# A change to a kernel

A Trainium2 kernel in Tile. Each change is traced through the code before it is run; then its result is given, and at the end why.

## The inputs

From the reference program:

~~~python
D_MODEL = 1024
BATCH = 1
SEQ = 512
DEPTH = 1
EPS = 1e-6
POOL_WINDOWS = (2, 4, 8, 16)
POOL_GROUP = D_MODEL // 8
POOL_WIDTH = len(POOL_WINDOWS) * POOL_GROUP
DIL_PAIRS = ((128, 1), (512, 4), (2048, 16))
DIL_HEADS_PER_GROUP = 4
DIL_HEADS = len(DIL_PAIRS) * DIL_HEADS_PER_GROUP
DIL_HEAD_DIM = 64
DIL_QKV_WIDTH = DIL_HEADS * DIL_HEAD_DIM
DIL_OUT_WIDTH = DIL_HEADS_PER_GROUP * DIL_HEAD_DIM
REL_BUCKETS = 32
REL_MAX_DIST = 2048
SB_HEADS = 4
SB_HEAD_DIM = 128
SB_WIDTH = SB_HEADS * SB_HEAD_DIM
SB_BLOCK = 128
S5_WIDTH = D_MODEL // 2
S5_CH = 16
S5_GROUPS = S5_WIDTH // S5_CH
S5_STATE = 64
FFN_HIDDEN = ((8 * D_MODEL + 3 * 256 - 1) // (3 * 256)) * 256
N_BRANCHES = 4
IN_WIDTH = POOL_WIDTH + 3 * DIL_QKV_WIDTH + 3 * SB_WIDTH + S5_WIDTH
BRANCH_WIDTHS = (POOL_WIDTH, DIL_OUT_WIDTH, SB_WIDTH, S5_WIDTH)
BRANCH_WIDTH = sum(BRANCH_WIDTHS)
kernel_name = 'hybrid_gated_mixer_trunk'
~~~

The reference program's inputs, by name, type and shape:

~~~text
x: float32 [1, 512, 1024]
attn_norm_g: float32 [1, 1024]
w_in: float32 [1, 1024, 4864]
pool_w: float32 [1, 4, 128, 128]
pool_scale: float32 [1, 512]
rel_bias: float32 [32, 12]
s5_a_re: float32 [1, 32, 64]
s5_a_im: float32 [1, 32, 64]
s5_log_dt: float32 [1, 32]
s5_b_re: float32 [1, 32, 64, 16]
s5_b_im: float32 [1, 32, 64, 16]
s5_c_re: float32 [1, 32, 16, 64]
s5_c_im: float32 [1, 32, 16, 64]
s5_d: float32 [1, 512]
s5_w_glu: float32 [1, 512, 1024]
w_branch: float32 [1, 1792, 1024]
w_gate: float32 [1, 4, 1024, 1024]
w_out: float32 [1, 1024, 1024]
ffn_norm_g: float32 [1, 1024]
w_up: float32 [1, 1024, 5632]
w_down: float32 [1, 2816, 1024]
final_norm_g: float32 [1024]
~~~

## The kernel

This version passes the check below. Parts that the changes do not touch are left out, as marked.

~~~python
import math
from contextlib import ExitStack
import numpy as np
import concourse.bass as bass
import concourse.tile as tile
from concourse import mybir
from concourse._compat import with_exitstack
F32 = mybir.dt.float32
F32R = mybir.dt.float32r
I32 = mybir.dt.int32
AF = mybir.ActivationFunctionType
ALU = mybir.AluOpType
AX = mybir.AxisListType
PSUM = bass.MemoryType.PSUM
DRAM = bass.MemoryType.DRAM
P = 128
T = 512
D = 1024
KT = D // P
EPS = 1e-6
FFN = 2816
NH = FFN // P
POOL_WINDOWS = (2, 4, 8, 16)
REL_BUCKETS = 32
REL_MAX_DIST = 2048
BIAS_L = (383, 255, 255)
BIAS_N = sum(BIAS_L) + 1
TWO_PI = 2.0 * math.pi
C1 = 6.28125
C2 = TWO_PI - C1
MAGIC = 12582912.0
LN2_HI = 0.693359375
LN2_LO = math.log(2.0) - LN2_HI
PI_F = 3.1415925
CST_ID = 0
CST_UP = 128
CST_LOW = 256
CST_M = 384
CST_CNT = 512
CST_W = CST_CNT + 64
N_SLOTS = 61
N_RAW = 2
N_PM = 3
S5_RATE = 0.9
SB_RATE = 1.0
MAX_LAG = 4.0
H_WAIT = 4
SB_T = 2
SB_O = 2
DIL_O = 1
N_WARM = 8
N_HALVED = 2
BC_AT = 7
PREP = (0, 1, 2, 2, 1, 1)
N_PLAIN = 7
W0_PIECES = {0: 1, 1: 3, 4: 2, 6: 2}
S5_PAR = 48
S5_W = S5_PAR + 4 * 256
class _Paced:
    def __init__(self, eng, note):
        self._eng = eng
        self._note = note
    def __getattr__(self, name):
        f = getattr(self._eng, name)
        def call(out, *args, **kw):
            n = 1
            for d in out.shape[1:]:
                n *= d
            slow = name in ("matmul", "transpose") and args[-1].dtype == F32
            self._note(n * (4 if slow else 1))
            return f(out, *args, **kw)
        return call
def _advance(clock, key, cost):
    clock[key] = cost + (clock[key] if key == "pe" else max(clock[key], clock["pe"]))
@with_exitstack
def hybrid_trunk(ctx: ExitStack, tc: tile.TileContext, a: dict, out: bass.AP):
    nc = tc.nc
    G, SY = nc.gpsimd, nc.sync
    clock = {"pe": 0.0, "v": 0.0, "a": 0.0}
    V = _Paced(nc.vector, lambda n: _advance(clock, "v", 0.09 + 1.04e-3 * n))
    A = _Paced(nc.scalar, lambda n: _advance(clock, "a", 0.20 + 0.83e-3 * n))
    PE = _Paced(nc.tensor, lambda n: _advance(clock, "pe", max(0.42e-3 * n, 0.1)))
    ctx.enter_context(tc.manual_schedule())
    gp = ctx.enter_context(tc.tile_pool(name="consts", bufs=1))
    sp = ctx.enter_context(tc.tile_pool(name="slots", bufs=N_SLOTS))
    wp = ctx.enter_context(tc.tile_pool(name="weights", bufs=2))
    sm = ctx.enter_context(tc.tile_pool(name="small", bufs=1))
    pm = ctx.enter_context(tc.tile_pool(name="pmain", bufs=N_PM, space=PSUM))
    pa = ctx.enter_context(tc.tile_pool(name="pside", bufs=8 - N_PM, space=PSUM))
    dp = ctx.enter_context(tc.tile_pool(name="scratch", bufs=1, space=DRAM))
    mixers = ExitStack()
    cp = mixers.enter_context(tc.tile_pool(name="mixer_consts", bufs=1))
    extra = [None]
    uid = [0]
    def nm_(nm):
        uid[0] += 1
        return f"{nm}_{uid[0]}"
    def slot(nm):
        return sp.tile([P, T], F32, tag="s", name=nm_(nm))
    def small(shape, nm, dt=F32):
        n = nm_(nm)
        return cp.tile(shape, dt, tag=n, name=n)
    def main_ps(nm):
        return pm.tile([P, T], F32, tag="mm", name=nm_("m_" + nm))
    def side_ps(nm):
        return pa.tile([P, T], F32, tag="at", name=nm_("s_" + nm))
    def r_(t):
        return t.bitcast(F32R)
    def split(src, nm, mk=None):
        mk = mk or slot
        hi = mk(nm + "h")
        lo = mk(nm + "l")
        A.copy(r_(hi), src)
        V.tensor_tensor(r_(lo), src, hi, ALU.subtract)
        return r_(hi), r_(lo)
    specs = (
        [("w_in", 17 + c, 2048) for c in range(2)]
        + [("w_in", 2 + 3 * w + g, 2048) for g in range(3) for w in range(3)]
        + [("w_in", i, 2048) for i in (11, 13, 15, 0, 1, 12, 14, 16)]
        + [("w_g0", n, 1536) for n in range(8)]
        + [("w_g1", n, 1280) for n in range(8)]
# ... lines 122 to 126 left out
    for part in range(2):
        specs += [
            ("w_up", j, 2048) if j < N_PLAIN else ("w_ups", j - N_PLAIN, 2048)
            for j in range(NH // 2 * part, NH // 2 * (part + 1))
        ]
        specs += [("w_down", 8 * part + n, 1408) for n in range(8)]
    class Chunk:
        def h(self, k, c, w, nw):
            o = k * nw + c
            return self.hi[:, o : o + w]
        def l(self, k, c, w, nw):
            o = k * nw + c
            return self.lo[:, o : o + w]
    loaded, ready = [], []
    used = [0]
    def load_next(pieces=1):
        key, i, n = specs[len(loaded)]
        raw = wp.tile([P, 2048], F32, tag="raw", name=nm_("raw"), bufs=N_RAW)
        for s in range(pieces):
            sl = slice(s * n // pieces, (s + 1) * n // pieces)
            SY.dma_start(raw[:, sl], a[key][i][:, sl])
        loaded.append((raw, n))
    ext = {}
    def split_steps():
# ... lines 151 to 153 left out
        ch.hi = wp.tile([P, 2048], F32R, tag="hi", name=nm_("hi"))
        ch.lo = wp.tile([P, 2048], F32R, tag="lo", name=nm_("lo"))
        ready.append(ch)
        def cut(hi, lo, c0, c1):
            def hi_():
                A.copy(hi[:, c0:c1], raw[:, c0:c1])
            def lo_():
                V.tensor_tensor(lo[:, c0:c1], raw[:, c0:c1], hi[:, c0:c1].bitcast(F32), ALU.subtract)
            return hi_, lo_
        if not halved:
# ... lines 164 to 168 left out
        def sums():
            V.tensor_tensor(q[:, 1::2], q[:, 3:4].to_broadcast([P, 2, 512]), q[:, 0:2][:, ::-1], ALU.add)
            V.tensor_tensor(q[:, 0], q[:, 0], q[:, 1], ALU.add)
        def sum4():
            V.tensor_tensor(q[:, 2], q[:, 2], q[:, 0], ALU.add)
# ... lines 174 to 191 left out
    def emit(steps, *names):
        for n in names:
            for f in steps.pop(n, ()):
                f()
    def flush(steps):
        for n in ("ha", "la", "sum", "ha2", "la2", "sum4", "hb", "lb", "hc", "lc", "ld"):
            emit(steps, n)
    def open_chunk():
        c = used[0]
        used[0] += 1
        while len(loaded) < min(len(ready) + N_RAW, len(specs)):
            load_next()
        steps = {}
        if len(ready) < min(c + 2, len(specs)):
            steps = split_steps()
        return ready[c], steps
    def split_next(pieces=2):
        raw, n = loaded[len(ready)]
        ch = Chunk()
        ch.hi = wp.tile([P, 2048], F32R, tag="hi", name=nm_("hi"))
        ch.lo = wp.tile([P, 2048], F32R, tag="lo", name=nm_("lo"))
        ready.append(ch)
        for s in range(pieces):
            sl = slice(s * n // pieces, (s + 1) * n // pieces)
            A.copy(ch.hi[:, sl], raw[:, sl])
            V.tensor_tensor(ch.lo[:, sl], raw[:, sl], ch.hi[:, sl].bitcast(F32), ALU.subtract)
    def next_chunk():
        c = used[0]
        used[0] += 1
        while len(loaded) < min(len(ready) + N_RAW, len(specs)):
            load_next()
        while len(ready) < min(c + 2, len(specs)):
            if specs[len(ready)][0] == "w_ups":
                flush(split_steps())
            else:
                split_next()
        return ready[c]
    def mm3(ps, ch, c, nw, acts, k0=0):
        n = len(acts)
        for k, (ah, al) in enumerate(acts):
            wh, wl = ch.h(k0 + k, c, P, nw), ch.l(k0 + k, c, P, nw)
            PE.matmul(ps, wh, ah, start=k == 0, stop=False)
            PE.matmul(ps, wh, al, start=False, stop=False)
            PE.matmul(ps, wl, ah, start=False, stop=k == n - 1)
    active = []
    def start(gen, rate=1.0):
        active.append([gen, 0, rate, 0.0])
        return active[-1]
# ... lines 240 to 245 left out
            if e[1] > 0:
                e[1] -= 1
                continue
            if max(clock["v"], clock["a"]) - clock["pe"] > MAX_LAG and not force:
                continue
            try:
                w = next(e[0])
                e[1] = (w or 1) - 1
            except StopIteration:
                active.remove(e)
    def finish(e):
        while e in active:
            tick(True)
    ones = gp.tile([P, P], F32, name="ones")
    G.memset(ones, 1.0)
    warm = gp.tile([P, 1], F32, name="warm")
    A.activation(warm, ones[:, 0:1], AF.Square)
    ps = side_ps("warm")
    for _ in range(N_WARM):
        nc.tensor.matmul(ps[:, 0:P], ones, ones, start=True, stop=True)
    cols = gp.tile([P, 32], F32, name="cols")
    xr = []
    raw0 = wp.tile([P, 2048], F32, tag="raw", name=nm_("raw"), bufs=N_RAW)
    loaded.append((raw0, 2048))
    for kt in range(KT):
        t = slot("x")
        SY.dma_start(t, a["x"][kt])
        if kt == 0:
            SY.dma_start(cols, a["cols"])
        xr.append(t)
        if kt in W0_PIECES:
            sl = slice(256 * kt, 256 * (kt + W0_PIECES[kt]))
            SY.dma_start(raw0[:, sl], a["w_in"][specs[0][1]][:, sl])
    load_next(2)
    cst = gp.tile([P, CST_W], F32, name="cst")
    SY.dma_start(cst, a["cst"])
    ident = cst[:, CST_ID : CST_ID + P]
    epsc = gp.tile([P, 1], F32, name="epsc")
    G.memset(epsc, EPS)
    zcol = cp.tile([P, 1], F32, name="zcol")
    G.memset(zcol, 0.0)
    halfpi = cp.tile([P, 1], F32, name="halfpi")
    G.memset(halfpi, math.pi / 2)
    relb = cp.tile([33, 12], F32, name="relb")
    G.memset(relb[32:33], -1e30)
    SY.dma_start(relb[0:32], a["rel"])
    parts = []
    for lo_ in (0, 512):
        w = min(T, BIAS_N - lo_)
        oh = slot("oh")
        SY.dma_start(oh[0:33, :w], a["oh"][:, lo_ : lo_ + w])
        parts.append((lo_, w, oh))
    load_next()
    def g1(kt):
        return cols[:, kt : kt + 1]
    def g2(kt):
        return cols[:, 8 + kt : 9 + kt]
    def g3(kt):
        return cols[:, 16 + kt : 17 + kt]
    def sumsq_add(acc, src):
        sq = slot("sq")
        A.activation(sq, src, AF.Square)
        if acc is None:
            return sq
        V.tensor_tensor(acc, acc, sq, ALU.add)
        return acc
    def inv_rms(ps, n):
        def s_(nm):
            return gp.tile([P, n], F32, name=nm_(nm))
        ms = s_("ms")
        V.tensor_scalar(ms, ps, 1.0 / D, EPS, ALU.mult, ALU.add)
        rt = s_("rt")
        A.activation(rt, ps, AF.Sqrt, scale=1.0 / D, bias=epsc)
        r0 = s_("r0")
        V.reciprocal(r0, rt)
        t = s_("nt")
        V.tensor_tensor(t, r0, r0, ALU.mult)
        V.scalar_tensor_tensor(t, t, -0.5, ms, ALU.mult, ALU.mult)
        r = s_("rr")
        V.scalar_tensor_tensor(r, t, 1.5, r0, ALU.add, ALU.mult)
        return r
    def diags(r, nm):
        o = []
        for b in range(4):
            dg = sm.tile([P, P], F32, tag="dg", name=nm_("dg"), bufs=4)
            V.tensor_scalar(dg, ident, r[:, b : b + 1], None, ALU.mult)
            o.append(dg)
        return o
    def bcast_rows(dgs, rb):
        ps = side_ps("bc")
        for b in range(4):
            PE.matmul(ps[:, b * P : (b + 1) * P], ones, dgs[b], start=True, stop=True)
        A.copy(rb, ps)
    def ssq_mm(acc):
        ps = side_ps("ssq")
        for b in range(4):
            PE.matmul(ps[:, b : b + 1], acc[:, b * P : (b + 1) * P], ones[:, 0:1], start=True, stop=True)
        return ps
    xg = []
    ch0 = Chunk()
    ch0.hi = wp.tile([P, 2048], F32R, tag="hi", name=nm_("hi"))
    ch0.lo = wp.tile([P, 2048], F32R, tag="lo", name=nm_("lo"))
    ready.append(ch0)
    for kt in range(KT):
        hi, lo = slot("xh"), slot("xl")
        A.activation(r_(hi), xr[kt], AF.Copy, scale=g1(kt))
        V.scalar_tensor_tensor(r_(lo), xr[kt], g1(kt), hi, ALU.mult, ALU.subtract)
        xg.append((r_(hi), r_(lo)))
        if kt in W0_PIECES:
            sl = slice(256 * kt, 256 * (kt + W0_PIECES[kt]))
            A.copy(ch0.hi[:, sl], raw0[:, sl])
            V.tensor_tensor(ch0.lo[:, sl], raw0[:, sl], ch0.hi[:, sl].bitcast(F32), ALU.subtract)
    rb = cp.tile([P, T], F32, name="rb")
    rb8 = slot("rb8")
    env = {}
    bias_d = dp.tile([12, BIAS_N], F32, name="bias_d")
    bias = {}
    def bias_tables():
        rh, rl = split(relb, "rel", lambda nm: small([33, 12], nm))
        ohs = []
        for lo_, w, oh in parts:
            ohr = slot("ohr")
            A.copy(r_(ohr[0:33, :w]), oh[0:33, :w])
            ohs.append(ohr)
        yield 2
        bvs = []
        for (lo_, w, oh), ohr in zip(parts, ohs):
            ps = side_ps("bias")
            PE.matmul(ps[0:12, :w], rh, r_(ohr[0:33, :w]), start=True, stop=False)
            PE.matmul(ps[0:12, :w], rl, r_(ohr[0:33, :w]), start=False, stop=True)
            bv = slot("biasv")
            A.copy(bv[0:12, :w], ps[0:12, :w])
            bvs.append(bv)
        yield
        for (lo_, w, oh), bv in zip(parts, bvs):
            SY.dma_start(bias_d[:, lo_ : lo_ + w], bv[0:12, :w])
        yield
        off = 0
        for g in range(3):
            w = 256 if g == 0 else 128
            for h in range(4):
                if h * w % T == 0:
                    bt = slot("bias")
                bias[g, h] = bt[:, h * w % T : h * w % T + w]
                src = bias_d[4 * g + h]
                SY.dma_start(bias[g, h], bass.AP(src.tensor, src.offset + off, [[1, P], [1, w]]))
            off += BIAS_L[g]
    s5 = cp.tile([P, S5_W], F32, name="s5p")
    are, aim, ldt = s5[:, 0:16], s5[:, 16:32], s5[:, 32:48]
    def s5mat(i):
        return s5[:, S5_PAR + 256 * i : S5_PAR + 256 * (i + 1)].rearrange("p (r c) -> p r c", c=16)
    b_re, b_im, c_re, c_im = (s5mat(i) for i in range(4))
    def reduce_angle(x, shape):
        k = small(shape, "k")
        V.tensor_scalar(k, x, 1.0 / TWO_PI, MAGIC, ALU.mult, ALU.add)
        V.tensor_scalar(k, k, MAGIC, None, ALU.subtract)
        V.scalar_tensor_tensor(x, k, -C1, x, ALU.mult, ALU.add)
        V.scalar_tensor_tensor(x, k, -C2, x, ALU.mult, ALU.add)
        V.tensor_scalar(x, x, PI_F, -PI_F, ALU.min, ALU.max)
    def precise_exp(x, shape):
        V.tensor_scalar(x, x, -87.0, 88.0, ALU.max, ALU.min)
        k = small(shape, "ek")
        V.tensor_scalar(k, x, 1.0 / math.log(2.0), MAGIC, ALU.mult, ALU.add)
        V.tensor_scalar(k, k, MAGIC, None, ALU.subtract)
        r = small(shape, "er")
        V.scalar_tensor_tensor(r, k, -LN2_HI, x, ALU.mult, ALU.add)
        V.scalar_tensor_tensor(r, k, -LN2_LO, r, ALU.mult, ALU.add)
        acc = small(shape, "ea")
        V.tensor_scalar(acc, r, 1.0 / math.factorial(8), None, ALU.mult)
        for n in range(7, 0, -1):
            V.scalar_tensor_tensor(acc, acc, 1.0 / math.factorial(n), r, ALU.add, ALU.mult)
        p2 = small(shape, "e2", I32)
        V.tensor_scalar(p2, k, 127.0, 8388608.0, ALU.add, ALU.mult)
        res = small(shape, "ex")
        V.scalar_tensor_tensor(res, acc, 1.0, p2.bitcast(F32), ALU.add, ALU.mult)
        return res
    mrow = cst[:, CST_M : CST_M + P]
    def blocks(t):
        return t.rearrange("p (r g j c) -> p r g j c", r=4, g=2, j=4)
    us_d = dp.tile([4 * P, T], F32, name="us_d")
    y_d = [dp.tile([P, T], F32, name=f"y_d{q}") for q in range(4)]
    ys5 = []
    pw_b = [cp.tile([P, T], F32, name=f"pw_b{i}") for i in range(2)]
    pw_c = [cp.tile([P, T], F32, name=f"pw_c{i}") for i in range(2)]
    mt = cp.tile([P, T], F32, name="mt")
    s_re = cp.tile([P, T], F32, name="s_re")
    s_im = cp.tile([P, T], F32, name="s_im")
    cw_re = cp.tile([P, 4, 32], F32, name="cw_re")
    cw_im = cp.tile([P, 4, 32], F32, name="cw_im")
    for t in (*pw_b, *pw_c, mt, s_re, s_im, cw_re, cw_im):
        G.memset(t, 0.0)
    def s5_gen():
        SY.dma_start(s5, a["s5"])
        yield 2
        dtt = precise_exp(ldt, [P, 16])
        lr = small([P, 64], "lr")
        V.tensor_tensor(lr[:, 0:16], are, dtt, ALU.mult)
        th = small([P, 16], "th")
        V.tensor_tensor(th, aim, dtt, ALU.mult)
        for n in range(1, 4):
            V.tensor_scalar(lr[:, 16 * n : 16 * n + 16], lr[:, 0:16], float(n + 1), None, ALU.mult)
        yield
        mag = precise_exp(lr, [P, 64])
        yield
        reduce_angle(th, [P, 16])
        ang = small([P, 64], "ang")
        for n in range(4):
            V.tensor_scalar(ang[:, 16 * n : 16 * n + 16], th, float(n + 1), None, ALU.mult)
        reduce_angle(ang, [P, 64])
        sn = small([P, 64], "sn")
        A.activation(sn, ang, AF.Sin)
        hs = small([P, 64], "hs")
        A.activation(hs, ang, AF.Sin, scale=0.5)
        yield
        cs = small([P, 64], "cs")
# ... lines 461 to 473 left out
        V.tensor_scalar(phi_h, phi, MAGIC / 8192.0, None, ALU.add)
        V.tensor_scalar(phi_h, phi_h, MAGIC / 8192.0, None, ALU.subtract)
        phi_l = small([P, 16], "phl")
        V.tensor_tensor(phi_l, phi, phi_h, ALU.subtract)
        phi_k = small([P, 16], "phk")
        V.tensor_scalar(phi_k, phi_h, 1.0 / TWO_PI, None, ALU.mult)
# ... lines 480 to 498 left out
        V.tensor_tensor(d2, nr, aim, ALU.mult)
        V.tensor_tensor(cf_im, cf_im, d2, ALU.subtract)
        V.tensor_tensor(cf_im, cf_im, den, ALU.mult)
        yield
        def bc16(t):
            return t.unsqueeze(2).to_broadcast([P, 16, 16])
# ... lines 505 to 508 left out
        V.tensor_tensor(tb, b_im, bc16(cf_im), ALU.mult)
        V.tensor_tensor(bb_re, bb_re, tb, ALU.subtract)
        V.tensor_tensor(bb_im, b_im, bc16(cf_re), ALU.mult)
        V.tensor_tensor(tb, b_re, bc16(cf_im), ALU.mult)
        V.tensor_tensor(bb_im, bb_im, tb, ALU.add)
        yield
        def powers(x_re, x_im, q, n0, neg_im):
            rs = slice(4 * q, 4 * q + 4)
            t1, t2 = slot("t1"), slot("t2")
            def v4(t, i):
                return t[:, 256 * i : 256 * i + 256].rearrange("p (r j c) -> p r j c", r=4, j=4)
            def xb(x):
                return x[:, rs].unsqueeze(2).to_broadcast([P, 4, 4, 16])
            def pb(w):
                return w[:, n0 : n0 + 4, rs].rearrange("p n r -> p r n").unsqueeze(3).to_broadcast([P, 4, 4, 16])
            o_re, o_im = (pw_c if neg_im else pw_b)
            for i, (x, w) in enumerate(((x_re, pw_re), (x_im, pw_im))):
                V.tensor_tensor(v4(t1, i), xb(x), pb(w), ALU.mult)
            for i, (x, w) in enumerate(((x_re, pw_im), (x_im, pw_re))):
                V.tensor_tensor(v4(t2, i), xb(x), pb(w), ALU.mult)
            for g in range(2):
                ps_ = slice(64 * g, 64 * g + 64)
                V.tensor_tensor(blocks(o_re)[ps_, :, g], v4(t1, 0)[ps_], v4(t1, 1)[ps_], ALU.subtract)
                if neg_im:
                    V.scalar_tensor_tensor(
                        blocks(o_im)[ps_, :, g], v4(t2, 0)[ps_], -1.0, v4(t2, 1)[ps_], ALU.mult, ALU.subtract
                    )
                else:
                    V.tensor_tensor(blocks(o_im)[ps_, :, g], v4(t2, 0)[ps_], v4(t2, 1)[ps_], ALU.add)
            return o_re, o_im
        yts = []
        for q in range(4):
            up = slot("up")
            for g in range(2):
                for jr in range(4):
                    base = (g * 4 + jr) * 16
                    SY.dma_start(
                        up[base : base + 16].rearrange("p (r m) -> p r m", r=4),
                        us_d[q * P : (q + 1) * P].rearrange("(r g c) (j m) -> g j c r m", r=4, g=2, j=4)[g, 3 - jr],
                    )
            bp = powers(bb_re, bb_im, q, 0, False)
            A.copy(cw_re[:, :, 0:16], c_re[:, 4 * q : 4 * q + 4])
            A.activation(cw_im[:, :, 0:16], c_im[:, 4 * q : 4 * q + 4], AF.Copy, scale=-1.0)
            yield
            at = []
            for src in bp:
                ps = side_ps("tr")
                for r in range(4):
                    PE.transpose(ps[:, r * P : (r + 1) * P], src[:, r * P : (r + 1) * P], ident)
                t = slot("at")
                A.copy(t, ps)
                at.append(t)
            psk = side_ps("psk")
            for i, cw in enumerate((cw_re, cw_im)):
                for r in range(4):
                    o = psk[32 * r : 32 * r + 32, 0:P]
                    PE.matmul(o, cw[:, r], bp[i][:, r * P : (r + 1) * P], start=i == 0, stop=i == 1)
            kq = cp.tile([P, P], F32, tag="kq", name=nm_("kq"))
            A.copy(kq, psk[:, 0:P])
            yield
            psk = side_ps("psk")
            PE.transpose(psk[:, 0:P], kq, ident)
            kk = small([P, 4, 16], "kk")
            A.copy(kk, psk[:, 0:P].rearrange("p (r c) -> p r c", r=4)[:, :, 0:16])
            k_d = dp.tile([P, 64], F32, name=f"k_d{q}")
# ... lines 574 to 622 left out
            def v3(t):
                return t.rearrange("p (r m) -> p r m", r=4)
# ... lines 625 to 667 left out
    def perm_out(t, g):
        if g == 0:
            return t
        if g == 1:
            return t.rearrange("p (r l) -> p l r", r=4)
        return t.rearrange("p (b l a) -> p l b a", b=4, a=4)
    def perm_in(t, g):
        if g == 0:
            return t
        if g == 1:
            return t.rearrange("p (l r) -> p l r", r=4)
        return t.rearrange("p (l b a) -> p l b a", b=4, a=4)
    dq, dk, dv, vfs = [], [], [], []
    stats = [cp.tile([P, 4, 2, 4], F32, name=f"stat{g}") for g in range(3)]
    nat = [stats[0]] + [cp.tile([P, 4, 2, 4], F32, name=f"nat{g}") for g in (1, 2)]
    nmx = cp.tile([P, 3, 4, 4], F32, name="nmx")
    stat_d = [dp.tile([T, 8], F32, name=f"stat_d{g}") for g in range(3)]
    f_d = [dp.tile([T, 4], F32, name=f"f_d{g}") for g in range(3)]
    probs = {}
    ydil = []
    def move(d, t, g, store):
        if g < 2:
            v = d.rearrange("(b p) e -> p b e", b=4) if g == 0 else d.rearrange("(p b) e -> p b e", b=4)
            pairs = [(v, t)]
        else:
            v = d.rearrange("(l b a) e -> a l b e", b=4, a=4)
            pairs = [(v[i], t[i::4]) for i in range(4)]
        for x, y in pairs:
            if store:
                SY.dma_start(x, y)
            else:
                SY.dma_start(y, x)
    def dil_score(g, hp, bl):
        tq, tk = dq[2 * g + hp], dk[2 * g + hp]
        ps = [side_ps("sc") for _ in range(2)]
# ... lines 703 to 732 left out
    def v_gen(g):
        vt = [slot("v"), slot("v")]
        for hb in range(2):
            ps = side_ps("vt")
            for bb in range(2):
                b = 2 * hb + bb
                for n in range(2):
                    o = bb * 256 + n * P
                    PE.transpose(ps[:, o : o + P], vfs[2 * g - 2 + n][:, b * P : (b + 1) * P], ident)
            A.copy(vt[hb], ps)
        dv.append(vt)
        yield
    def dil_gen():
# ... lines 746 to 788 left out
        for s in range(len(units) + 1 + DIL_O):
            if s > DIL_O and (s - DIL_O) % 2 == 0:
# ... lines 791 to 806 left out
                if g == 0:
                    yt[hp] = slot("ydil")
                    A.copy(yt[hp], po)
                else:
                    V.tensor_tensor(perm_in(yt[hp], g), perm_out(po, g), perm_in(yt[hp], g), ALU.add)
                if g == 2:
                    ydil.append(split(yt[hp], "yd"))
            if 1 <= s <= len(units):
# ... lines 815 to 817 left out
                for st in {id(probs[g, h, b][0]): probs[g, h, b][0] for b in range(4)}.values():
                    tot = sum(probs[g, h, b][3] for b in range(4) if probs[g, h, b][0] is st)
                    pt = side_ps("pt")
                    for c in range(tot // P):
                        PE.transpose(pt[:, c * P : (c + 1) * P], st[:, c * P : (c + 1) * P], ident)
                    wt = slot("wt")
                    A.copy(wt[:, :tot], pt[:, :tot])
                    wts[h, g][id(st)] = wt
            if s < len(units):
# ... lines 827 to 837 left out
    def sb_gen():
        units = [(h, b) for h in range(4) for b in range(4)]
        bes, wts, pos = {}, {}, {}
        for s in range(len(units) + SB_T + SB_O):
            if s >= SB_T + SB_O:
                u = s - SB_T - SB_O
                h, b = units[u]
                if b == 0:
                    pos[h] = side_ps("sbo")
                for c in range(b + 1):
                    PE.matmul(
# ... lines 849 to 856 left out
            if SB_T <= s < len(units) + SB_T:
                u = s - SB_T
                h, b = units[u]
                n = (b + 1) * P
                pt = side_ps("wt")
                for c in range(b + 1):
                    PE.transpose(pt[:, c * P : (c + 1) * P], bes[u][:, c * P : (c + 1) * P], ident)
                wts[u] = slot("wt")
                A.copy(wts[u][:, :n], pt[:, :n])
            if s < len(units):
                h, b = units[s]
                n = (b + 1) * P
                dg = slice(b * P, n)
                ps = side_ps("z")
                PE.matmul(ps[:, :n], sq[h][:, dg], sk[h][:, :n], start=True, stop=True)
                be, om = slot("be"), slot("om")
                bes[s] = be
                A.activation(om[:, :n], ps[:, :n], AF.Sigmoid, scale=-z_scale)
                A.activation(be[:, :n], ps[:, :n], AF.Sigmoid, scale=z_scale)
                V.tensor_tensor(om[:, dg], om[:, dg], m_up, ALU.max)
                V.tensor_tensor(be[:, dg], be[:, dg], m_low, ALU.mult)
# ... lines 878 to 882 left out
    def pool_load():
        pw = slot("pw")
        SY.dma_start(pw, a["pool_w"])
        yield 2
        pwt.append(split(pw, "pw"))
    def pool_gen(g, u):
# ... lines 889 to 900 left out
        p_ = slot("p")
        V.scalar_tensor_tensor(p_[:, 16:], s[:, 16:], 1.0 / w, u[:, 16:], ALU.mult, ALU.subtract)
        V.tensor_tensor(s[:, :16], s[:, :16], cst[:, CST_CNT + 16 * g : CST_CNT + 16 * g + 16], ALU.mult)
        V.tensor_tensor(p_[:, :16], s[:, :16], u[:, :16], ALU.subtract)
        ph, pl = split(p_, "p")
        yield 2
        pwh, pwl = pwt[0]
        ps = side_ps("pw")
        wsl = slice(g * P, (g + 1) * P)
        PE.matmul(ps, pwh[:, wsl], ph, start=True, stop=False)
        PE.matmul(ps, pwh[:, wsl], pl, start=False, stop=False)
        PE.matmul(ps, pwl[:, wsl], ph, start=False, stop=True)
        hi, lo = slot("yph"), slot("ypl")
        A.activation(r_(hi), ps, AF.Copy, scale=cols[:, 24 + g : 25 + g])
        V.scalar_tensor_tensor(r_(lo), ps, cols[:, 24 + g : 25 + g], hi, ALU.mult, ALU.subtract)
        ypool[g] = (r_(hi), r_(lo))
    start(bias_tables())
    start(pool_load())
    e_s5 = start(s5_gen(), S5_RATE)
    def evac_u5(ps, f):
        u = slot("us")
        V.tensor_tensor(
            u.rearrange("p (j m) -> p m j", j=4),
            ps.rearrange("p (m j) -> p m j", j=4),
            rb.rearrange("p (m j) -> p m j", j=4),
            ALU.mult,
        )
        SY.dma_start(us_d[f * P : (f + 1) * P], u)
    pss = [side_ps("u5"), side_ps("u5"), main_ps("u5"), main_ps("u5")]
    used[0] = 1
    for k, (ah, al) in enumerate(xg):
        for n in range(2):
            wh, wl = ch0.h(k, n * P, P, 256), ch0.l(k, n * P, P, 256)
            PE.matmul(pss[n], wh, ah, start=k == 0, stop=False)
            PE.matmul(pss[n], wh, al, start=False, stop=False)
            PE.matmul(pss[n], wl, ah, start=False, stop=k == KT - 1)
    acc = None
    for kt in range(KT):
        acc = sumsq_add(acc, xr[kt])
        if kt == 1:
            split_next()
    ch = next_chunk()
    mm3(pss[2], ch, 0, 256, xg)
    rc = inv_rms(ssq_mm(acc)[:, 0:4], 4)
    dgs = diags(rc, "r1")
    mm3(pss[3], ch, P, 256, xg)
    bcast_rows(dgs, rb)
    V.tensor_scalar(rb8, rb, 0.125, None, ALU.mult)
    for n in range(4):
        evac_u5(pss[n], n)
    tick()
    tick()
    def act_stationary(ps, ch, tk):
        for k, (ah, al) in enumerate(xg):
            PE.matmul(ps[:, 0:256], ah[:, tk], ch.h(k, 0, 256, 256), start=k == 0, stop=False)
            PE.matmul(ps[:, 0:256], al[:, tk], ch.h(k, 0, 256, 256), start=False, stop=False)
            PE.matmul(ps[:, 0:256], ah[:, tk], ch.l(k, 0, 256, 256), start=False, stop=k == KT - 1)
    e_dil = start(dil_gen())
    for g in range(3):
        for lst, scale in ((dq, rb8), (dk, rb)):
            ch = next_chunk()
            for n in range(2):
                ps = main_ps("qk")
                mm3(ps, ch, n * P, 256, xg)
                t = slot("qk")
                V.tensor_tensor(perm_out(t, g), perm_in(ps, g), perm_in(scale, g), ALU.mult)
                lst.append(t)
                tick()
        ch = next_chunk()
        if g == 0:
            vt = [slot("v"), slot("v")]
            for b in range(4):
                ps = main_ps("v")
                act_stationary(ps, ch, slice(b * P, (b + 1) * P))
                A.activation(
                    vt[b // 2][:, (b % 2) * 256 : (b % 2) * 256 + 256],
                    ps[:, 0:256],
                    AF.Copy,
                    scale=rc[:, b : b + 1],
                )
                if b % 2:
                    tick()
            dv.append(vt)
        else:
            for n in range(2):
                ps = main_ps("v")
# ... lines 987 to 993 left out
    def sb_qk(c):
        for lst in (sq, sk):
            ch = next_chunk()
            for n in range(2):
                ps = main_ps("sqk")
                mm3(ps, ch, n * P, 256, xg)
                t = slot("sqk")
                V.tensor_tensor(t, ps, rb, ALU.mult)
                lst.append(t)
                tick()
    def sb_v(c):
        ch = next_chunk()
        vt = [slot("sv"), slot("sv")]
        for b in range(4):
            ps = main_ps("sv")
            act_stationary(ps, ch, slice(b * P, (b + 1) * P))
            A.activation(
                vt[b // 2][:, (b % 2) * 256 : (b % 2) * 256 + 256], ps[:, 0:256], AF.Copy, scale=rc[:, b : b + 1]
            )
            if b % 2:
                tick()
        sv.append(vt)
    e_pool = []
    def pool_u(c):
        ch = next_chunk()
        for n in range(2):
            ps = main_ps("u")
            mm3(ps, ch, n * P, 256, xg)
            u = slot("u")
            V.tensor_tensor(u, ps, rb, ALU.mult)
            e_pool.append(start(pool_gen(2 * c + n, u)))
            tick()
# ... lines 1026 to 1034 left out
    def branch(bi, acts, first=False, last=False):
        kts = len(acts)
        for nt in range(8):
# ... lines 1038 to 1044 left out
            psb = main_ps("b")
            mm3(psb, ch, 0, P, acts, k0=KT)
            if first:
                V.tensor_tensor(merged[nt], psb, gt, ALU.mult)
            else:
                V.tensor_tensor(gt, psb, gt, ALU.mult)
                V.tensor_tensor(merged[nt], merged[nt], gt, ALU.add)
# ... lines 1052 to 1074 left out
    xo = []
    for kt in range(KT):
        t = slot("xo")
        SY.dma_start(t, a["x"][kt])
# ... lines 1079 to 1081 left out
    fp = ctx.enter_context(tc.tile_pool(name="ffn", bufs=1))
    def keep(nm):
        n = nm_(nm)
        return fp.tile([P, T], F32, tag=n, name=n)
    for nm in ("hi", "lo"):
        ext[nm] = lambda nm=nm: fp.tile([P, 1536], F32R, tag="a" + nm, name=nm_("a" + nm), bufs=2)
    x2, x2g = [], []
# ... lines 1089 to 1104 left out
    def glu_up(psg, psu):
        tg, tu = slot("tg"), slot("tu")
        V.tensor_tensor(tg, psg, rb2, ALU.mult)
        A.activation(tg, tg, AF.Silu)
        V.tensor_tensor(tu, psu, rb2, ALU.mult)
        V.tensor_tensor(tu, tu, tg, ALU.mult)
        hi, lo = slot("hh"), slot("hl")
        A.copy(r_(hi), tu)
        hid.append((r_(hi), r_(lo)))
        return lambda: V.tensor_tensor(r_(lo), tu, hi, ALU.subtract)
    H = T // 2
    h0, h1 = slice(0, H), slice(H, T)
    xs = {n: [None] * 4 for n in ("B11", "B21", "B22", "T1", "T2", "T3", "T4")}
    def halves_gen():
        def high(src):
            hi = slot("xsh")
            A.copy(r_(hi), src)
            return src, hi
        def low(pair, left, right):
            src, hi = pair
            lo = slot("xsl")
            V.tensor_tensor(r_(lo), src, hi, ALU.subtract)
            for (n, k), hf in ((left, h0), (right, h1)):
                xs[n][k] = (r_(hi)[:, hf], r_(lo)[:, hf])
        pair = None
        for k in range(4):
# ... lines 1131 to 1133 left out
            if k % 2 == 0:
                pair = slot("xsp")
            A.copy(pair[:, h1 if k % 2 else h0], s1[:, h0])
            hs = high(s2)
            if k % 2:
                hp = high(pair)
            yield
            ta, tb = slot("xst"), slot("xsu")
            V.tensor_tensor(ta[:, h0], s1[:, h0], s1[:, h1], ALU.subtract)
            V.tensor_tensor(ta[:, h1], s2[:, h1], s1[:, h1], ALU.subtract)
            V.scalar_tensor_tensor(tb[:, h0], ta[:, h0], -1.0, s2[:, h1], ALU.mult, ALU.subtract)
            V.scalar_tensor_tensor(tb[:, h1], tb[:, h0], -1.0, s2[:, h0], ALU.mult, ALU.subtract)
            low(hs, ("B21", k), ("B22", k))
            ha, hb = high(ta), high(tb)
# ... lines 1148 to 1153 left out
    def prod(ps, hi, lo, q, xn, first=False):
        def mm(w, x, start=False, stop=False):
            PE.matmul(ps, w, x, start=start, stop=stop, skip_group_check=not first)
        for k, (ah, al) in enumerate(xs[xn]):
            o = 512 * q + P * k
            mm(hi[:, o : o + P], ah, start=first and k == 0)
            mm(hi[:, o : o + P], al)
            mm(lo[:, o : o + P], ah, stop=k == 3)
    def up_halved(late):
        ch, st = open_chunk()
        pa_, pb_ = side_ps("fa"), main_ps("fb")
        ac, b1, b2 = pa_[:, h0], pb_[:, h0], pb_[:, h1]
        mu, cn = slot("mu"), slot("cn")
# ... lines 1167 to 1169 left out
        emit(st, "la")
        A.copy(mu[:, h0], ac)
        prod(b1, ch.ahi, ch.alo, 2, "B21", first=True)
        emit(st, "sum")
        late[1]()
        emit(st, "ha2", "la2", "sum4")
        prod(ac, ch.hi, ch.lo, 0, "T2")
        A.copy(mu[:, h1], ac)
        prod(b2, ch.hi, ch.lo, 1, "T1", first=True)
        emit(st, "hb")
        A.copy(cn[:, h0], b2)
        emit(st, "lb")
        prod(ac, ch.hi, ch.lo, 3, "T3")
# ... lines 1183 to 1189 left out
        tu, hi, lo = slot("tu"), slot("hh"), slot("hl")
        hid.append((r_(hi), r_(lo)))
        def high():
            V.scalar_tensor_tensor(tu[:, h0], ac, -1.0, mu[:, h0], ALU.mult, ALU.mult)
            V.scalar_tensor_tensor(tu[:, h1], cn[:, h1], -1.0, mu[:, h1], ALU.mult, ALU.mult)
            A.copy(r_(hi), tu)
        def low():
            V.tensor_tensor(r_(lo), tu, hi, ALU.subtract)
        return high, low
    hk = NH // 2
    for part in range(2):
        hid = []
        late = (lambda: None,) * 2
        for j in range(hk * part, hk * (part + 1)):
# ... lines 1204 to 1220 left out
            emit(st, "sum", "ha2", "la2", "sum4", "hb", "lb")
            psu = side_ps("fu") if j < 2 else main_ps("fu")
            mm3(psu, ch, P, 256, x2g)
            if j == 0:
# ... lines 1225 to 1228 left out
            low = glu_up(psg, psu)
            for _ in range(PREP[j] if j < 6 else 0):
                next(prep)
            low()
            flush(st)
        for nt in range(8 - N_HALVED * part):
            if nt == 0:
# ... lines 1236 to 1239 left out
                flush(st)
            else:
                ch = next_chunk()
            ps = main_ps("d")
            mm3(ps, ch, 0, P, hid)
            V.tensor_tensor(x2[nt], ps, x2[nt], ALU.add)
            if part:
                acc = sumsq_add(acc, x2[nt])
    last = [(nt, next_chunk()) for nt in range(8 - N_HALVED, 8)]
    pq = [side_ps("ssq"), side_ps("ssq")]
    def down_half(nt, ch, hf, ps, ks):
        sl = slice(H * hf, H * hf + H)
        for k in ks:
            ah, al = hid[k]
            wh, wl = ch.h(k, 0, P, P), ch.l(k, 0, P, P)
            PE.matmul(ps[:, 0:H], wh, ah[:, sl], start=k == 0, stop=False)
            PE.matmul(ps[:, 0:H], wh, al[:, sl], start=False, stop=False)
            PE.matmul(ps[:, 0:H], wl, ah[:, sl], start=False, stop=k == len(hid) - 1)
    def ssq_half(hf, b, src, first, final):
        o = H * hf + b * P
        PE.matmul(pq[hf][:, b : b + 1], src[:, o : o + P], ones[:, 0:1], start=first, stop=final)
    def down_add(nt, hf, ps):
        sl = slice(H * hf, H * hf + H)
        V.tensor_tensor(x2[nt][:, sl], ps[:, 0:H], x2[nt][:, sl], ALU.add)
        sq = slot("sq")
        A.activation(sq[:, sl], x2[nt][:, sl], AF.Square)
        return sq
    def norm_bcast(hf):
        r = inv_rms(pq[hf][:, 0:2], 2)
        ps = side_ps("bc")
        def go():
            for b in range(2):
                PE.matmul(
                    ps[:, b * P : (b + 1) * P], r[:, b : b + 1].to_broadcast([P, P]), ident, start=True, stop=True
                )
        return ps, go
    outs = ((0, 2), (2, 4), (4, 6), (6, 7), (7, 8))
    def store_half(hf, ps, groups):
        sl = slice(H * hf, H * hf + H)
        for n0, n1 in groups:
            o = slot("out").rearrange("p (n t) -> p n t", n=2)
            for nt in range(n0, n1):
                V.scalar_tensor_tensor(o[:, nt - n0], x2[nt][:, sl], g3(nt), ps[:, 0:H], ALU.mult, ALU.mult)
            SY.dma_start(out[n0:n1].rearrange("n p t -> p n t")[:, :, sl], o[:, 0 : n1 - n0])
    kall = range(len(hid))
    A.activation(warm, ones[:, 0:1], AF.Sqrt)
    for nt, ch in last:
        ps = main_ps("d")
        down_half(nt, ch, 0, ps, kall)
        t = down_add(nt, 0, ps)
        V.tensor_tensor(acc[:, 0:H], acc[:, 0:H], t[:, 0:H], ALU.add)
    for nt, ch in last[:-1]:
        ps = main_ps("d")
        down_half(nt, ch, 1, ps, kall)
        t = down_add(nt, 1, ps)
        V.tensor_tensor(acc[:, H:], acc[:, H:], t[:, H:], ALU.add)
    for b in range(2):
        ssq_half(0, b, acc, True, True)
    bc0, go0 = norm_bcast(0)
    nt, ch = last[-1]
    ps = main_ps("d")
    down_half(nt, ch, 1, ps, kall[:BC_AT])
    go0()
    ssq_half(1, 0, acc, True, False)
    down_half(nt, ch, 1, ps, kall[BC_AT:])
    store_half(0, bc0, outs[:2])
    t = down_add(nt, 1, ps)
    store_half(0, bc0, outs[2:])
    ssq_half(1, 0, t, False, True)
    ssq_half(1, 1, acc, True, False)
    ssq_half(1, 1, t, False, True)
    bc1, go1 = norm_bcast(1)
    go1()
    store_half(1, bc1, outs)
def _bucket(dist):
    exact = REL_BUCKETS // 2
    df = np.maximum(dist, 1).astype(np.float32)
    large = exact + (
        np.log(df / np.float32(exact)) / np.float32(math.log(REL_MAX_DIST / exact)) * np.float32(REL_BUCKETS - exact)
    ).astype(np.int32)
    large = np.minimum(large, REL_BUCKETS - 1)
    return np.where(dist < exact, dist, large)
def _constants():
    cst = np.zeros((P, CST_W), np.float32)
    cst[:, CST_ID : CST_ID + P] = np.eye(P)
    qi = np.arange(P)[:, None]
    ci = np.arange(P)[None, :]
    cst[:, CST_UP : CST_UP + P] = ci >= qi
    cst[:, CST_LOW : CST_LOW + P] = ci < qi
    cst[:, CST_M : CST_M + P] = ci
    for g, w in enumerate(POOL_WINDOWS):
        cst[:, CST_CNT + 16 * g : CST_CNT + 16 * g + 16] = 1.0 / np.minimum(np.arange(16) + 1, w)
    oh = np.zeros((33, BIAS_N), np.float32)
    off = 0
    for g, n in enumerate(BIAS_L):
        s = np.arange(n)
        if g == 0:
            dist = 255 - s
            ok = (dist >= 0) & (dist <= P)
            tok = dist
        else:
            dist = 127 - s
            ok = dist >= 0
            if g == 2:
                ok &= dist % 4 == 0
            tok = 4 * dist
        bk = _bucket(np.clip(tok, 0, None))
        row = np.where(ok, bk, REL_BUCKETS)
        oh[row, off + n - 1 - s] = 1.0
        off += n
    return cst, oh
def _chunks(w, nw):
    k, n = w.shape
    return np.ascontiguousarray(
        w.reshape(k // P, P, n // nw, nw).transpose(2, 1, 0, 3).reshape(n // nw, P, (k // P) * nw)
    )
def _layout(inp):
    f = {k: np.asarray(v) for k, v in inp.items()}
    o = {}
    o["x"] = np.ascontiguousarray(f["x"][0].T).reshape(KT, P, T)
    def col(v, n):
        return v.reshape(n, P).T
    o["cols"] = np.ascontiguousarray(
        np.concatenate(
            [
                col(f["attn_norm_g"][0], 8),
# ... lines 1366 to 1369 left out
            ],
            axis=1,
        )
    )
    o["cst"], o["oh"] = _constants()
    o["rel"] = f["rel_bias"]
    o["pool_w"] = np.ascontiguousarray(f["pool_w"][0].transpose(1, 0, 2).reshape(P, 512))
    def gp(v):
        return v.reshape(16, 2, 64).transpose(1, 2, 0).reshape(P, 16)
    def gpc(v):
        return v.reshape(16, 2, 64, 16).transpose(1, 2, 0, 3).reshape(P, 256)
    ldt = np.repeat(f["s5_log_dt"][0][:, None], 64, axis=1)
    o["s5"] = np.ascontiguousarray(
        np.concatenate(
            [
                gp(f["s5_a_re"][0]),
                gp(f["s5_a_im"][0]),
                gp(ldt),
                gpc(f["s5_b_re"][0]),
                gpc(f["s5_b_im"][0]),
                gpc(f["s5_c_re"][0].transpose(0, 2, 1)),
                gpc(f["s5_c_im"][0].transpose(0, 2, 1)),
            ],
            axis=1,
        )
    )
    o["w_in"] = _chunks(f["w_in"][0], 256)
    wb = f["w_branch"][0]
    row = 0
    for b, kts in enumerate((4, 2, 4, 4)):
        o[f"w_g{b}"] = np.concatenate(
            [_chunks(f["w_gate"][0, b], P), _chunks(wb[row : row + kts * P], P)], axis=2
        )
        row += kts * P
    wg = f["s5_w_glu"][0].reshape(512, 2, 4, P).transpose(0, 2, 1, 3).reshape(512, 1024)
    o["w_glu"] = _chunks(wg, 512)
    o["w_out"] = _chunks(f["w_out"][0], 256)
    wu = f["w_up"][0].reshape(D, 2, NH, P).transpose(0, 2, 1, 3).reshape(D, 2 * FFN)
    up = _chunks(wu, 256)
    o["w_up"] = up[:N_PLAIN]
    hv = up[N_PLAIN:].reshape(NH - N_PLAIN, P, 2, 4, 2, P).transpose(0, 1, 4, 2, 3, 5)
    o["w_ups"] = np.ascontiguousarray(
        np.stack([hv[:, :, 0, 0], hv[:, :, 1, 1], hv[:, :, 0, 1], hv[:, :, 1, 0]], axis=2)
    ).reshape(NH - N_PLAIN, P, 2048)
    wd = f["w_down"][0]
    o["w_down"] = np.concatenate([_chunks(wd[: FFN // 2], P), _chunks(wd[FFN // 2 :], P)])
    return o
def kernel(**inputs):
    import concourse.bacc as _bacc
# ... lines 1419 to 1422 left out
    args = {
        k: nc.dram_tensor(f"in_{k}", v.shape, mybir.dt.from_np(v.dtype), kind="ExternalInput").ap()
        for k, v in arrays.items()
    }
    out = nc.dram_tensor("out_0", (KT, P, T), F32, kind="ExternalOutput").ap()
    with _tile.TileContext(nc) as tc:
        hybrid_trunk(tc, args, out)
    r = _run(nc, [{f"in_{k}": v for k, v in arrays.items()}], core_ids=[0])
    got = r.results[0]["out_0"].reshape(D, T)
    return np.ascontiguousarray(got.T)[None]
~~~

## The check

Each version is built for the chip and then run in the instruction-level simulator with its race detector on. The run must end, and the outputs must be finite and agree with the reference within bounds. A version can fail by a data race, a semaphore race, a deadlock, NaN or inf, wrong values, a read of memory that it has not written, or a refusal by the build. The simulator fills memory that was never written with NaN and refuses most reads of bytes that still belong to an earlier tile. Tile gives a tile its slot at its first write; tiles of one tag take their slots in the order in which the code first writes them, while other ready work may be reordered; a deadlock over slots is found when the kernel is built.

## Change 1, to the kernel above

~~~diff
--- before.py
+++ after.py
@@ -48,12 +48,13 @@
 SB_T = 2
 SB_O = 2
 DIL_O = 1
-N_WARM = 8
+N_WARM = 10
 N_HALVED = 2
 BC_AT = 7
 PREP = (0, 1, 2, 2, 1, 1)
 N_PLAIN = 7
-W0_PIECES = {0: 1, 1: 3, 4: 2, 6: 2}
+N_XW = 4
+W0_PIECES = {4: 2, 6: 2}
 S5_PAR = 48
 S5_W = S5_PAR + 4 * 256
 class _Paced:
@@ -264,18 +265,26 @@
     for _ in range(N_WARM):
         nc.tensor.matmul(ps[:, 0:P], ones, ones, start=True, stop=True)
     cols = gp.tile([P, 32], F32, name="cols")
-    xr = []
     raw0 = wp.tile([P, 2048], F32, tag="raw", name=nm_("raw"), bufs=N_RAW)
     loaded.append((raw0, 2048))
-    for kt in range(KT):
-        t = slot("x")
-        SY.dma_start(t, a["x"][kt])
+    s5big = cp.tile([P, 7 * T], F32, name="s5big")
+    xr, w0 = [], []
+    for kt in range(N_XW):
+        o = 768 * kt + (32 if kt else 0)
         if kt == 0:
-            SY.dma_start(cols, a["cols"])
-        xr.append(t)
+            SY.dma_start(s5big[:, 0:800], a["xw0"])
+        else:
+            SY.dma_start(s5big[:, o : o + 768], a["xw"][kt - 1])
+        xr.append(s5big[:, o : o + T])
+        w0.append(s5big[:, o + T : o + 768])
+    first_cols = s5big[:, 768:800]
+    for kt in range(N_XW, KT):
         if kt in W0_PIECES:
             sl = slice(256 * kt, 256 * (kt + W0_PIECES[kt]))
             SY.dma_start(raw0[:, sl], a["w_in"][specs[0][1]][:, sl])
+        t = slot("x")
+        SY.dma_start(t, a["x"][kt])
+        xr.append(t)
     load_next(2)
     cst = gp.tile([P, CST_W], F32, name="cst")
     SY.dma_start(cst, a["cst"])
@@ -347,14 +356,18 @@
     ch0.lo = wp.tile([P, 2048], F32R, tag="lo", name=nm_("lo"))
     ready.append(ch0)
     for kt in range(KT):
+        n = 1 if kt < N_XW else W0_PIECES.get(kt, 0)
+        if n:
+            sl = slice(256 * kt, 256 * (kt + n))
+            src = w0[kt] if kt < N_XW else raw0[:, sl]
+            A.copy(ch0.hi[:, sl], src)
+            V.tensor_tensor(ch0.lo[:, sl], src, ch0.hi[:, sl].bitcast(F32), ALU.subtract)
         hi, lo = slot("xh"), slot("xl")
-        A.activation(r_(hi), xr[kt], AF.Copy, scale=g1(kt))
-        V.scalar_tensor_tensor(r_(lo), xr[kt], g1(kt), hi, ALU.mult, ALU.subtract)
+        g = first_cols[:, kt : kt + 1]
+        A.activation(r_(hi), xr[kt], AF.Copy, scale=g)
+        V.scalar_tensor_tensor(r_(lo), xr[kt], g, hi, ALU.mult, ALU.subtract)
         xg.append((r_(hi), r_(lo)))
-        if kt in W0_PIECES:
-            sl = slice(256 * kt, 256 * (kt + W0_PIECES[kt]))
-            A.copy(ch0.hi[:, sl], raw0[:, sl])
-            V.tensor_tensor(ch0.lo[:, sl], raw0[:, sl], ch0.hi[:, sl].bitcast(F32), ALU.subtract)
+    V.tensor_copy(cols, first_cols)
     rb = cp.tile([P, T], F32, name="rb")
     rb8 = slot("rb8")
     env = {}
@@ -425,14 +438,11 @@
     us_d = dp.tile([4 * P, T], F32, name="us_d")
     y_d = [dp.tile([P, T], F32, name=f"y_d{q}") for q in range(4)]
     ys5 = []
-    pw_b = [cp.tile([P, T], F32, name=f"pw_b{i}") for i in range(2)]
-    pw_c = [cp.tile([P, T], F32, name=f"pw_c{i}") for i in range(2)]
-    mt = cp.tile([P, T], F32, name="mt")
-    s_re = cp.tile([P, T], F32, name="s_re")
-    s_im = cp.tile([P, T], F32, name="s_im")
+    s5t = [s5big[:, T * i : T * (i + 1)] for i in range(7)]
+    pw_b, pw_c, (mt, s_re, s_im) = s5t[0:2], s5t[2:4], s5t[4:7]
     cw_re = cp.tile([P, 4, 32], F32, name="cw_re")
     cw_im = cp.tile([P, 4, 32], F32, name="cw_im")
-    for t in (*pw_b, *pw_c, mt, s_re, s_im, cw_re, cw_im):
+    for t in (cw_re, cw_im):
         G.memset(t, 0.0)
     def s5_gen():
         SY.dma_start(s5, a["s5"])
@@ -939,6 +949,8 @@
         acc = sumsq_add(acc, xr[kt])
         if kt == 1:
             split_next()
+    for t in s5t:
+        G.memset(t, 0.0)
     ch = next_chunk()
     mm3(pss[2], ch, 0, 256, xg)
     rc = inv_rms(ssq_mm(acc)[:, 0:4], 4)
@@ -1267,13 +1279,23 @@
     def norm_bcast(hf):
         r = inv_rms(pq[hf][:, 0:2], 2)
         ps = side_ps("bc")
-        def go():
+        def go(ps=ps):
             for b in range(2):
                 PE.matmul(
                     ps[:, b * P : (b + 1) * P], r[:, b : b + 1].to_broadcast([P, P]), ident, start=True, stop=True
                 )
         return ps, go
     outs = ((0, 2), (2, 4), (4, 6), (6, 7), (7, 8))
+    def store_last(ps, ps2):
+        sl = slice(H, T)
+        rows = slot("rows")
+        A.copy(rows[:, 0:H], ps2[:, 0:H])
+        o = slot("out").rearrange("p (n t) -> p n t", n=2)
+        for i in range(2):
+            G.tensor_tensor(o[:, i], early[:, i], rows[:, 0:H], ALU.mult)
+        store_half(1, ps, ((2, 4), (4, 6)))
+        nc.scalar.dma_start(out[0:2].rearrange("n p t -> p n t")[:, :, sl], o)
+        store_half(1, ps, ((6, 7), (7, 8)))
     def store_half(hf, ps, groups):
         sl = slice(H * hf, H * hf + H)
         for n0, n1 in groups:
@@ -1298,19 +1320,25 @@
     bc0, go0 = norm_bcast(0)
     nt, ch = last[-1]
     ps = main_ps("d")
+    early = slot("early").rearrange("p (n t) -> p n t", n=2)
+    for i in range(2):
+        A.activation(early[:, i], x2[i][:, H:], AF.Copy, scale=g3(i))
     down_half(nt, ch, 1, ps, kall[:BC_AT])
     go0()
     ssq_half(1, 0, acc, True, False)
     down_half(nt, ch, 1, ps, kall[BC_AT:])
     store_half(0, bc0, outs[:2])
     t = down_add(nt, 1, ps)
-    store_half(0, bc0, outs[2:])
+    store_half(0, bc0, outs[2:4])
     ssq_half(1, 0, t, False, True)
     ssq_half(1, 1, acc, True, False)
     ssq_half(1, 1, t, False, True)
     bc1, go1 = norm_bcast(1)
-    go1()
-    store_half(1, bc1, outs)
+    go1(bc1)
+    bc2 = side_ps("bc")
+    go1(bc2)
+    store_half(0, bc0, outs[4:])
+    store_last(bc1, bc2)
 def _bucket(dist):
     exact = REL_BUCKETS // 2
     df = np.maximum(dist, 1).astype(np.float32)
@@ -1394,6 +1422,11 @@
         )
     )
     o["w_in"] = _chunks(f["w_in"][0], 256)
+    w0 = o["w_in"][17].reshape(P, KT, 256)
+    xw = np.concatenate([o["x"][:4], w0[:, :4].transpose(1, 0, 2)], axis=2)
+    o["xw0"] = np.ascontiguousarray(np.concatenate([xw[0], o["cols"]], axis=1))
+    o["xw"] = np.ascontiguousarray(xw[1:4])
+    del o["cols"]
     wb = f["w_branch"][0]
     row = 0
     for b, kts in enumerate((4, 2, 4, 4)):
~~~

### Trace

1. Hunks in order.
   - Constants: `N_WARM` 10, `N_XW = 4`, `W0_PIECES` loses keys 0 and 1.
   - Loads: a new `s5big` [P, 3584] in `cp`. Four DMAs fill it from `xw0` and `xw`; `x` 4..7 stay in slots; `raw0` gets only its upper half.
   - Split loop: takes sources from `w0` or `raw0` and gains from `first_cols`; `cols` is filled by a VectorE copy.
   - s5 buffers: seven `cp` tiles become views `s5t` of `s5big`, with their memsets moved after the sum-of-squares loop.
   - Tail: `go(ps=ps)`, `store_last`, slots `early` and `rows`, a third `bc` bank `bc2`, GpSimd multiplies, and one store from the ACT queue.
   - Host: builds `xw0` and `xw`, deletes `cols`.

2. Do the pieces overlap inside `s5big`? For kt=0, `o=0` and the DMA fills 0:800: x 0:512, weights 512:768, cols 768:800. For kt=1, `o = 768+32 = 800`, filling 800:1568. For kt=2 it fills 1568:2336, and for kt=3 2336:3104. All are disjoint and below 3584. `xr.append(s5big[:, o : o + T])` and `w0` (o+512 : o+768) match that order.

3. Does the host produce those shapes? `o["x"][:4]` is (4,128,512). `w0[:, :4].transpose(1, 0, 2)` is (4,128,256), taken from chunk 17, which equals `specs[0][1]`. The concatenation is (4,128,768). `xw[0]` plus the cols array is (128,800), since cols used to fill a [P, 32] tile by DMA. `xw[1:4]` is indexed by `kt - 1` = 0, 1, 2. The chunk layout is k*256+c, so `reshape(P, KT, 256)` yields K-tile k. `a["x"]` still holds all eight tiles for the later `xo` reload. The only printed reader of `a["cols"]` was the removed DMA.

4. Is every column of `ch0` written, and from written bytes? kt 0..3 have n=1, covering 0:1024 from `w0`. kt=4 has n=2: 1024:1536 from `raw0`, loaded under `kt in W0_PIECES`. kt=5 gives `.get(5, 0)` = 0. kt=6 covers 1536:2048, also loaded. `raw0[:, 0:1024]` stays unwritten, and its only readers are `raw0[:, sl]` for kt 4 and 6. `used[0] = 1` and `split_next` start at entry 1, so nothing else rereads it. `load_next(2)` first writes the second raw tile after `raw0`; two buffers hold both.

5. Who writes `cols` before its first read? `V.tensor_copy(cols, first_cols)` stands after the split loop. The loop itself uses `first_cols[:, kt : kt + 1]`, landed by the first DMA. `g2`, `g3` and `cols[:, 24 + g ...]` are read in code that follows. The wrapper's `args[-1].dtype` is evaluated only for matmul or transpose, so a two-operand copy is accepted.

6. Can the memsets destroy x, weights or gains too early? `for t in s5t: G.memset(t, 0.0)` covers 0:3584. Earlier readers are the split loop (ACT and VectorE), the `cols` copy, and `acc = sumsq_add(acc, xr[kt])`, all emitted before. The overlaps are within one tile, `s5big`, so the framework's access history puts a wait on the GpSimd memsets. `first_cols` has no reader after the copy. The PE reads xh/xl and `ch0`, never `s5big`.

7. Can an s5 generator write or read those views before the memsets? `start(s5_gen(), ...)` only appends. The generator advances through `tick`, whose first printed call comes after `evac_u5`. Between `start` and the memsets stand matmuls, `sumsq_add` and `split_next`, none ticking. So `powers` writes its g-blocks over zeros as before, and 3104:3584 is first written by the memset of `s5t[6]` (3072:3584). Readers of `mt`, `s_re` and `s_im` lie partly in left-out lines of `s5_gen`, after the same point.

8. Do views serve where tiles did? `t.rearrange("p (r g j c) ...")` splits a contiguous 512-column run with row pitch 3584; the partition stays dim 0. Slices for `PE.transpose` and `PE.matmul` are [P, 128]. Seven tiles of 2048 bytes become 14336 bytes in one, so space is equal. The early phase holds four slots fewer.

9. Pacing: `_advance` adds about 0.12 to `clock["v"]` for the cols copy, and 0.27 ms-free units of changed copy split (kt 1..3 now three copies, kt 0 one) add a little to ACT. That second phrase is loose: old pieces were 4 copies covering 1, 3, 2, 2 tiles, new ones are 6, so ACT gains 0.40 and VectorE 0.18 plus 0.12. This can move a `tick` step past `MAX_LAG`; `tick` is partly left out. It alters emission timing, not data, and slot pressure is not shown to rise.

10. Is `early` built from final values? In part 1 the down loop runs nt 0..5, so `x2[0]` and `x2[1]` are complete; `last` touches only 6 and 7. `early[:, i]` is [P,256] and so is `x2[i][:, H:]`. `g3(i)` reads `cols`.

11. PSUM at the tail: side tiles in write order are pq[0], bc0, pq[1], bc1, bc2. `inv_rms` has read pq[0] before `go0()`. bc0 stays live until `store_half(0, bc0, outs[4:])`. Even if all five stood at once, the side pool has 8-3 = 5 banks. Does `go1(bc2)` wait on something issued later? No: it needs only a free bank and `r`. Each matmul has start and stop over its own 128 columns, so clearing bits cannot lose a sum.

12. `store_last`: `A.copy(rows[:, 0:H], ps2[:, 0:H])` has ScalarE read bc2 while VectorE reads bc1, different banks, as the Trainium skill's PSUM page requires. `G.tensor_tensor(o[:, i], early[:, i], rows[:, 0:H], ALU.mult)` has three SBUF operands, so GpSimd's PSUM ban is met. Are both halves of `o` written before the DMA? i=0 and i=1 fill it. The transfer on `nc.scalar` is a plain fp32 copy, legal for HWDGE by the skill's DMA page. ACT waits there for GpSimd, which waits on the earlier `A.copy`; no cycle.

13. Output coverage: half 0 stores (0,2),(2,4), then `outs[2:4]` (4,6),(6,7), then (7,8). Half 1 stores (2,4),(4,6), the ACT store of 0:2, (6,7),(7,8). Each is written once. Early tiles compute (x2·g3)·r, as `store_half` does.

14. Weighing: no fault follows from the printed lines. The riskiest access is the zeroing of `s5big` over live x data, closed by `for t in s5t:` standing after the `sumsq_add` loop and before the first `tick()`, with tracked waits. The remaining doubt is emission shifted by pacing. The forecast is a pass.

Verdict before the run: it passes the check (chance of passing: 87 in 100).

### Result

The version passed the check. It also gave the right result on a Trainium2 chip.

## Why change 1 passed

A near version was refused by the build:

~~~text
ValueError: I-8680 (InstTensorTensor): ins[1], tensor 's_bc_1266_8673', is in PSUM, which the Pool engine (nc.gpsimd) cannot read or write, and the compiler refuses it. Issue this instruction on nc.vector or nc.scalar, or give it a tensor in SBUF
  line 1458, in kernel: hybrid_trunk(tc, args, out)
  line 1337, in hybrid_trunk: store_last(bc1)
  line 1293, in store_last: G.tensor_tensor(o[:, i], early[:, i], ps[:, 0:H], ALU.mult)
~~~

From that version to this one:

~~~diff
--- before.py
+++ after.py
@@ -1280,5 +1280,5 @@
         r = inv_rms(pq[hf][:, 0:2], 2)
         ps = side_ps("bc")
-        def go():
+        def go(ps=ps):
             for b in range(2):
                 PE.matmul(
@@ -1287,9 +1287,11 @@
         return ps, go
     outs = ((0, 2), (2, 4), (4, 6), (6, 7), (7, 8))
-    def store_last(ps):
+    def store_last(ps, ps2):
         sl = slice(H, T)
+        rows = slot("rows")
+        A.copy(rows[:, 0:H], ps2[:, 0:H])
         o = slot("out").rearrange("p (n t) -> p n t", n=2)
         for i in range(2):
-            G.tensor_tensor(o[:, i], early[:, i], ps[:, 0:H], ALU.mult)
+            G.tensor_tensor(o[:, i], early[:, i], rows[:, 0:H], ALU.mult)
         store_half(1, ps, ((2, 4), (4, 6)))
         nc.scalar.dma_start(out[0:2].rearrange("n p t -> p n t")[:, :, sl], o)
@@ -1333,7 +1335,9 @@
     ssq_half(1, 1, t, False, True)
     bc1, go1 = norm_bcast(1)
-    go1()
+    go1(bc1)
+    bc2 = side_ps("bc")
+    go1(bc2)
     store_half(0, bc0, outs[4:])
-    store_last(bc1)
+    store_last(bc1, bc2)
 def _bucket(dist):
     exact = REL_BUCKETS // 2
~~~

The easiest break is the operand `G.tensor_tensor` takes for the broadcast norm. That norm is produced by `PE.matmul` into a `side_ps("bc")` tile, which is PSUM. The near version passed it directly: `G.tensor_tensor(o[:, i], early[:, i], ps[:, 0:H], ALU.mult)`. The build refused it, naming `ins[1]`, tensor `s_bc_1266_8673`, "in PSUM, which the Pool engine (nc.gpsimd) cannot read or write". The rule comes from the message, and the Trainium skill's PSUM page states it too.

In this version `A.copy(rows[:, 0:H], ps2[:, 0:H])` moves the row into an SBUF slot on ScalarE, which may read PSUM. The multiply then reads `early`, `rows` and writes `o`, all from the SBUF slot pool.

The copy reads `bc2`, filled by `go1(bc2)`, while `store_half(1, ps, ...)` reads `bc1` on VectorE. Two tiles keep the two readers in different banks. Whether one shared `bc` tile would have failed is not run.

At the start, the memsets of `s5t` are emitted after the `sumsq_add` loop and the `cols` copy. They touch the same tile `s5big` as the earlier readers, so the framework's tracking orders them. No run shows the memsets placed earlier.

The trace in hindsight. The forecast was right. Step 12 decided it: three SBUF operands for `G.tensor_tensor`, with the PSUM row copied out by ScalarE. Step 11 correctly counts five side tiles against 8-3 = 5 banks. Step 9 is false at "0.27 ms-free units of changed copy split": two extra copies cost 2 × 0.20 = 0.40 on ScalarE and 2 × 0.09 = 0.18 on VectorE, as the same step then says. Step 6 is too wide at "never `s5big`": it holds only up to the memsets, since `PE.transpose` in `s5_gen` later reads the `pw_b` views of `s5big`, as step 8 says. Step 14 ranks the zeroing of `s5big` as riskiest; the pass covers it only where it stands. Step 9 rested on the partly left-out `tick`, step 7 partly on left-out lines of `s5_gen`. The pass settles for this version the doubts about slot pressure and shifted emission; the chip run gave right values.

To carry over. When a multiply moves to GpSimd, check where each operand lives: a matmul result in PSUM must first be copied to SBUF by ScalarE or VectorE. If another engine reads the same result at that time, check that the two readers use different PSUM banks or are ordered.
